# A change to a kernel

A Trainium2 kernel in raw Bass. Each change is traced through the code before it is run; then its result is given, and at the end why.

## The inputs

From the reference program:

~~~python
D_MODEL = 1024
BATCH = 1
SEQ = 1024
DEPTH = 1
D_MIX = D_MODEL
D_SGU = D_MIX // 2
SGU_GROUPS = 4
SGU_GROUP_DIM = D_SGU // SGU_GROUPS
CHUNK = 128
N_HEADS = 8
HEAD_DIM = (D_MIX - D_SGU) // N_HEADS
N_KV_HEADS = 2
GQA_GROUP = N_HEADS // N_KV_HEADS
ROT_DIM = HEAD_DIM // 4
ROPE_THETA = 500000.0
IDX_HEADS = 8
IDX_DIM = 64
TOPK_MAX = 256
Q_BLOCK = 128
D_FF = 4 * D_MODEL
EPS = 1e-6
COL_SIZES = (D_SGU, D_SGU,
             N_HEADS * HEAD_DIM,
             N_KV_HEADS * HEAD_DIM,
             N_KV_HEADS * HEAD_DIM,
             IDX_HEADS * IDX_DIM,
             IDX_DIM,
             IDX_HEADS)
D_IN = sum(COL_SIZES)
_first_inputs = first_inputs
_narrow_inputs = first_inputs
RWKV_WIDTH = D_MODEL // 2
RWKV_HEAD = 64
RWKV_HEADS = RWKV_WIDTH // RWKV_HEAD
DECAY_LORA = 64
AAA_LORA = 64
GATE_LORA = 128
LNX_EPS = 64e-5
DECAY_SCALE = math.exp(-0.5)
SSM_WIDTH = D_MODEL // 2
SSM_GROUP = 16
SSM_GROUPS = SSM_WIDTH // SSM_GROUP
SSM_STATE = 64
def setup_inputs(seed=0):
    out = dict(first_inputs(seed))
    for name, value in second_inputs(seed + 1).items():
        if name != "x":
            out[name + "_2"] = value
    return out
def setup_inputs(seed=0):
    import zlib
    import numpy as np
    out = dict(_drawn_inputs(seed))
    spreads = {}
    factors = {}
    for name, (base, spread) in spreads.items():
        noise = np.random.default_rng([zlib.crc32(name.encode()), seed]).standard_normal(out[name].shape)
        drawn = base * np.exp(spread * noise) if base else spread * noise
        out[name] = __import__('jax').numpy.asarray(drawn.astype(out[name].dtype))
    for name, factor in factors.items():
        out[name] = (out[name] * factor).astype(out[name].dtype)
    return out
~~~

## The kernel

This version passes the check below. Parts that the changes do not touch are left out, as marked.

~~~python
from contextlib import ExitStack
import numpy as np
import concourse.bass as bass
from concourse import mybir
P = 128
S = 1024
D = 1024
HALF = 512
KT = D // P
NT = S // P
D_SGU = 512
HEADS = 8
HD = 64
# ... lines 14 to 22 left out
RING = 4
EPS = 1e-6
LNX_EPS = 64e-5
DECAY_SCALE = float(np.exp(-0.5))
# ... lines 27 to 42 left out
    ("inv_freq", 1), ("eps", 1), ("lnx_eps", 1), ("minus_pi", 1),
]
COL_AT = {}
_n = 0
for _name, _k in COLS:
    COL_AT[_name] = (_n, _k)
# ... lines 49 to 55 stand in the diff
for _name, _k in CONSTS:
    CONST_AT[_name] = (_n, _k)
    _n += _k
N_CONSTS = _n
class Signal:
    def __init__(self, nc, ctx, name):
        self.sem = nc.alloc_semaphore(name) if ctx is None else ctx.enter_context(nc.semaphore(name))
# ... lines 63 to 67 left out
        self.sem, self.of, self.base, self.every = of.sem, of, base, every
    def at(self, count):
        return self.of.n + self.base + self.every * count
class Core:
    def __init__(self, nc, ctx, dram):
# ... lines 73 to 75 left out
        self.psum = ctx.enter_context(nc.psum_tensor("psum", [P, 8, HALF], F32))
        self.ring = self.sbuf(ctx, "weight_ring", [P, RING, KT * P])
# ... lines 78 to 82 left out
        self.slab_loaded = [self.flag(f"slab_loaded_{i}") for i in range(RING)]
        self.slab_used = self.flag("slab_used")
        self.slab_high = self.flag("slab_high")
        self.slab_split = self.flag("slab_split")
# ... lines 87 to 89 left out
        self.acc_free = self.flag("acc_free")
# ... lines 91 to 125 left out
    def stay_busy(self, pe, bank, times):
        for _ in range(times):
            pe.matmul(self.psum[:, bank, 0:P], self.const("ident"), self.const("ident"), start=True, stop=True)
# ... lines 129 to 135 left out
    def const(self, name):
        at, n = CONST_AT[name]
        return self.consts[:, at:at + n]
# ... lines 139 to 145 left out
    def wait(self, n=None):
# ... lines 147 to 150 left out
def split(dve, chain, x, high, low):
    sem, value = chain
    dve.tensor_copy(high, x).then_inc(sem, 1)
    dve.wait_ge(sem, value)
    return dve.tensor_tensor(out=low, in0=x, in1=high.bitcast(F32), op=ALU.subtract)
def round_tile(act, K, k, x, high):
    act.activation(high[:, k, :], x[:, k, :], ACT.Copy).then_inc(K.tile_high.sem, 1)
def rest_of_tile(dve, K, high0, k, x, high, low):
    dve.wait_ge(K.tile_high.sem, high0 + k + 1)
    dve.tensor_tensor(out=low[:, k, :], in0=x[:, k, :], in1=high[:, k, :].bitcast(F32), op=ALU.subtract) \
        .then_inc(K.tile_split.sem, 1)
def prefetch(sp, K, after, used0, total):
# ... lines 163 to 165 left out
    for last in range(total - RING, total):
        slot = last % RING
        sp.wait_ge(K.slab_used.sem, used0 + RING + last + 1)
        sp.dma_start(K.ring[:, slot, 0:cols], weights[slot]).then_inc(K.slab_loaded[slot].sem, 16)
def rms_norm(nc, K, ctx, src, tiles, out, gain, bias=None, add=None, size=None, eps="eps",
             side=None, store=None):
# ... lines 172 to 183 left out
                def _(sp):
                    if side:
                        sp.dma_start(side[0], side[1]).then_inc(K.load_done.sem, 16)
                        K.load_done.n += 16
                        sp.wait_ge(K.load_done.sem, K.load_done.n)
                    if store is not None:
                        for t in range(tiles):
                            sp.wait_ge(K.scaled.sem, scaled0 + t + 1)
                            sp.dma_start(store[:, t, :], out[:, t, :]).then_inc(K.store_done.sem, 16)
                        K.store_done.n += 16 * tiles
                        sp.wait_ge(K.store_done.sem, K.store_done.n)
            @block.scalar
            def _(act):
                for p in range(pairs):
                    if p >= 2:
                        act.wait_ge(K.sq_used.sem, used0 + p - 1)
                    act.activation(sq[:, p % 2, :], src[:, 2 * p, :], ACT.Square).then_inc(K.sq_ready.sem, 1)
                act.wait_ge(K.sq_used.sem, used0 + pairs)
                act.activation(root[:], K.psum[:, 4:6, :], ACT.Ln, scale=1.0 / size, bias=K.col(eps)) \
                    .then_inc(K.root_ready.sem, 1)
                act.wait_ge(K.root_ready.sem, root0 + 1)
                act.activation(root[:], root[:], ACT.Exp, scale=-0.5).then_inc(K.scale_ready.sem, 1)
                if bias is not None:
                    for t in range(tiles):
                        act.wait_ge(K.scaled.sem, scaled0 + t + 1)
                        ins = act.activation(out[:, t, :], out[:, t, :], ACT.Identity, bias=bias(t))
                        ins.then_inc(K.act_done.sem, 1)
            @block.tensor
            def _(pe):
                for p in range(pairs):
                    pe.wait_ge(K.pair_summed.sem, pair0 + p + 1)
                    for h in range(2):
                        mm = pe.matmul(K.psum[:, 4 + h, :], K.const("ones"),
                                       sq[:, p % 2, h * HALF:(h + 1) * HALF],
                                       start=(p == 0), stop=(p == pairs - 1))
                    mm.then_inc(K.sq_used.sem, 1)
# ... lines 220 to 240 left out
                def _(pool):
                    for t in range(1, tiles, 2):
                        pool.wait_ge(K.scaled.sem, scaled0 + t + 1)
                        pool.tensor_tensor(out=out[:, t, :], in0=src[:, t, :], in1=add[:, t, :], op=ALU.add)
# ... lines 245 to 255 left out
        def _(sp):
            for to, of in pairs:
                sp.dma_start(to, of).then_inc(K.load_done.sem, 16)
                K.load_done.n += 16
            sp.wait_ge(K.load_done.sem, K.load_done.n)
# ... lines 261 to 277 left out
def opening(nc, K, x, of, cos, sin, room, w_val):
    LATER = 2 * KT
    FIRST_BY_PE, ALTERNATE = KT + 1, 3
    psum = K.psum
    with ExitStack() as ctx:
# ... lines 283 to 291 left out
        used0, loaded0, load0 = K.slab_used.n + RING, [f.n for f in K.slab_loaded], K.load_done.n
        sq0, sq_used0, root0, dve0, act0, pe0 = (f.n for f in (K.sq_ready, K.sq_used, K.root_ready, K.dve_done,
                                                               K.act_done, K.pe_done))
        _, after = K.turn_of_ring()
# ... lines 296 to 303 left out
        def wait_slab(eng, s):
            eng.wait_ge(K.slab_loaded[s % RING].sem, loaded0[s % RING] + 16 * (s // RING + 1))
        with nc.Block() as block:
            @block.sync
            def _(sp):
# ... lines 309 to 314 left out
                for s in range(LATER):
                    if s >= RING:
                        wait_emptied(sp, s - RING)
                    sp.dma_start(K.ring[:, s % RING, :], K.dram["w_ada"][s]).then_inc(K.slab_loaded[s % RING].sem, 16)
                sp.dma_start(w_val, K.dram["w_val"]).then_inc(w_val_landed.sem, 16)
                weights, cols = after
                for slot in range(RING):
                    wait_emptied(sp, LATER - RING + slot)
                    sp.dma_start(K.ring[:, slot, 0:cols], weights[slot]).then_inc(K.slab_loaded[slot].sem, 16)
# ... lines 324 to 363 left out
            def _(dve):
                c = Chain(dve, K.dve_done)
                def add_slab(i):
# ... lines 367 to 369 left out
                    w = K.ring[:, s % RING, :]
# ... lines 371 to 380 left out
                c.step(dve.memset(quarter[:], float(np.pi / 2)))
# ... lines 382 to 385 left out
                reduce_angle(dve, c, sin[:], turns, angle, 0.0)
# ... lines 387 to 407 left out
            def _(act):
# ... lines 409 to 411 left out
                act.sem_inc(K.acc_free.sem, 2)
# ... lines 413 to 427 left out
                act.activation(cos[:], sin[:], ACT.Abs).then_inc(K.act_done.sem, 1)
                act.wait_ge(K.act_done.sem, act0 + 2)
                act.activation(cos[:], cos[:], ACT.Sin, scale=-1.0, bias=quarter[:]).then_inc(K.act_done.sem, 1)
                act.activation(sin[:], sin[:], ACT.Sin).then_inc(K.act_done.sem, 1)
                for h in range(2):
                    act.wait_ge(K.pe_done.sem, pe0 + 2 + h)
                    act.activation(row[:, h * HALF:(h + 1) * HALF], psum[0:1, 2 + h, :], ACT.Copy).then_inc(row_kept.sem, 1)
                for t in (1, 3, 5):
                    shifted(t)
        for f, many in ((landed[0], 16), (landed[1], 16), (K.load_done, 16), (K.slab_used, len(by_pe)), (K.sq_ready, KT),
                        (K.sq_used, KT), (K.pe_done, 4), (K.act_done, 4), (K.root_ready, 2), (row_kept, 2),
                        (w_val_landed, 16), (slab_added, len(by_dve))):
# ... lines 440 to 445 stand in the diff
    high, low = parts
    psum = K.psum
    used0, loaded0 = K.slab_used.n + RING, [f.n for f in K.slab_loaded]
    ahead, after = K.turn_of_ring()
    assert ahead
    with ExitStack() as ctx:
        w_high = K.sbuf(ctx, "weight_high", [P, 2, KT * P], F32R)
        w_low = K.sbuf(ctx, "weight_low", [P, 2, KT * P], F32R)
        turned = room[:, 0:2 * S].rearrange("p (a s) -> p a s", a=2)
        slots = [room[:, 2 * S:3 * S], room[:, 3 * S:4 * S], rot[:, N - 2, :], rot[:, N - 1, :]]
        landed = [K.shared_flag(f"landed_{n}") for n in range(4)]
        landed0 = [f.n for f in landed]
        mod_added, values_made, values_copied = K.shared_flag("mod_added"), K.pe_done, K.dve_done
        LATER = 4 * KT
        high0, split0, tile0, xhigh0, kept0 = K.slab_high.n, K.slab_split.n, K.tile_split.n, K.tile_high.n, K.acc_free.n + 2
        swapped, times_sin, times_cos, rotated = (
            K.flag(n).sem for n in ("rot_swapped", "rot_times_sin", "rot_times_cos", "rotated"))
        def two(bank):
            return psum[:, bank:bank + 2, :].rearrange("p b f -> p (b f)")
        def wait_used(eng, t):
            eng.wait_ge(K.slab_used.sem, used0 + t + 1)
        with nc.Block() as block:
            @block.sync
            def _(sp):
                def load(t):
                    sp.wait_ge(K.slab_split.sem, split0 + t - RING + 1)
                    sp.dma_start(K.ring[:, t % RING, :], weights[t]).then_inc(K.slab_loaded[t % RING].sem, 16)
                for q in range(4):
                    sp.dma_start(slots[q], K.dram["w_ada"][2 * KT + q]).then_inc(landed[q].sem, 16)
                load(RING)
                load(RING + 1)
                for t in range(N):
                    if t + 2 + RING < N:
                        load(t + 2 + RING)
                    for q in range(4 * t + 4, min(4 * t + 8, LATER)):
                        sp.wait_ge(mod_added.sem, mod_added.n + q - 3)
                        sp.dma_start(slots[q % 4], K.dram["w_ada"][2 * KT + q]).then_inc(landed[q % 4].sem, 16)
# ... lines 483 to 498 stand in the diff
                        pe.wait_ge(values_copied.sem, values_copied.n + n - 3)
                    for k in range(KT):
                        mm = pe.matmul(psum[:, 4 + n % 4, 0:136], x[:, k, n * P:(n + 1) * P], w_val[:, k, :],
                                       start=(k == 0), stop=(k == KT - 1))
                    mm.then_inc(values_made.sem, 1)
                for t in range(N):
# ... lines 505 to 510 stand in the diff
                        at = slice(k * P, (k + 1) * P)
                        for m, (w, v) in enumerate(((w_high, high), (w_high, low), (w_low, high))):
                            for h in range(2):
                                mm = pe.matmul(psum[:, 2 * (t % 2) + h, :], w[:, t % 2, at],
# ... lines 515 to 548 stand in the diff
                        .then_inc(rotated, 1)
                def copy_values(n):
                    dve.wait_ge(values_made.sem, values_made.n + n + 1)
                    dve.tensor_copy(val[:, n, :], psum[:, 4 + n % 4, 0:P])
                    dve.tensor_scalar(w_idx[:, n, :], psum[:, 4 + n % 4, P:P + HEADS], HEADS ** -0.5, None,
                                      op0=ALU.mult).then_inc(values_copied.sem, 1)
                def add_mod(q):
# ... lines 556 to 580 left out
    K.slab_high.n += N
    K.slab_split.n += N
    K.acc_free.n += N
    K.tile_high.n += KT
    for f, many in ((mod_added, LATER), (values_made, NT), (values_copied, NT)) + tuple((f, 16 * LATER // 4) for f in landed):
# ... lines 586 to 594 left out
def index_scores(nc, K, rot, w_idx, score, bits):
    QI, KI, BANKS, RELUS = 5, 9, 4, 3
    steps = [(b, h) for b in SCORED for h in range(HEADS)]
    with ExitStack() as ctx:
# ... lines 599 to 601 left out
        psum = K.psum
# ... lines 603 to 606 left out
        with nc.Block() as block:
            @block.tensor
            def _(pe):
                for i, (b, h) in enumerate(steps):
                    if i >= BANKS:
                        pe.wait_ge(relu_done, i - BANKS + 1)
                    rows, n = slice((h % 2) * HD, (h % 2 + 1) * HD), (b + 1) * P
                    for lo in range(0, n, HALF):
                        w = min(HALF, n - lo)
                        mm = pe.matmul(psum[:, 2 * (i % BANKS) + lo // HALF, 0:w],
                                       rot[rows, QI + h // 2, b * P:(b + 1) * P], rot[rows, KI, lo:lo + w],
                                       start=True, stop=True)
                    mm.then_inc(scores_ready, 1)
            @block.scalar
            def _(act):
                for i, (b, h) in enumerate(steps):
                    act.wait_ge(scores_ready, i + 1)
                    if i >= RELUS:
                        act.wait_ge(score_added, i - RELUS + 1)
                    n = (b + 1) * P
                    act.activation(relu[:, i % RELUS, 0:n], keys(2 * (i % BANKS), n), ACT.Relu, scale=HD ** -0.5) \
                        .then_inc(relu_done, 1)
            @block.vector
            def _(dve):
                for i, (b, h) in enumerate(steps):
                    n = (b + 1) * P
                    s, w = score[:, score_at(b):score_at(b) + n], w_idx[:, b, h:h + 1]
                    dve.wait_ge(relu_done, i + 1)
                    if h == 0:
                        ins = dve.tensor_scalar(s, relu[:, i % RELUS, 0:n], w, None, op0=ALU.mult)
                    else:
                        dve.wait_ge(score_added, i)
                        ins = dve.scalar_tensor_tensor(out=s, in0=relu[:, i % RELUS, 0:n], scalar=w, in1=s,
                                                       op0=ALU.mult, op1=ALU.add)
                    ins.then_inc(score_added, 1)
            @block.gpsimd
            def _(pool):
                for bit in range(31):
                    pool.memset(bits[:, 0, bit:bit + 1], (2 << bit) - 1)
                    pool.memset(bits[:, 1, bit:bit + 1], 1 << bit)
                pool.memset(score[:, 0:score_at(2)], 0.0).then_inc(causal_done, 1)
                pool.wait_ge(causal_done, 1)
                for b in (0, 1):
                    own = score[:, score_at(b) + b * P:score_at(b + 1)]
                    pool.affine_select(out=own, in_=own, pattern=[[-1, P]], compare_op=ALU.is_ge, fill=AWAY,
                                       base=0, channel_multiplier=1).then_inc(causal_done, 1)
                for a, b in enumerate(SCORED):
                    pool.wait_ge(score_added, HEADS * (a + 1))
                    own = score[:, score_at(b) + b * P:score_at(b + 1)]
                    pool.affine_select(out=own, in_=own, pattern=[[-1, P]], compare_op=ALU.is_ge, fill=FAR,
                                       base=0, channel_multiplier=1).then_inc(causal_done, 1)
GATED_SQUARES, GATED_SUM = (5, 6, 9), 0
def select_and_gate(nc, K, parts, merged, score, bits, rot, found):
# ... lines 660 to 668 left out
    ahead, after = K.turn_of_ring()
    assert ahead
    with ExitStack() as ctx:
# ... lines 672 to 676 left out
        w_high = K.sbuf(ctx, "weight_high", [P, 2, KT * P], F32R)
        w_low = K.sbuf(ctx, "weight_low", [P, 2, KT * P], F32R)
# ... lines 679 to 695 left out
        used0, loaded0, load0 = K.slab_used.n, [f.n for f in K.slab_loaded], K.load_done.n
# ... lines 697 to 705 left out
        with nc.Block() as block:
            @block.sync
            def _(sp):
                sp.dma_start(w[:], K.dram["w_spatial"]).then_inc(K.load_done.sem, 16)
                sp.dma_start(bias[:], K.dram["b_spatial"].broadcast_to([P, 4, P])).then_inc(K.load_done.sem, 16)
                for s in range(RING, slabs):
                    sp.wait_ge(K.slab_used.sem, used0 + s + 1)
                    sp.dma_start(K.ring[:, s % RING, :], K.dram["w_u"][s - RING]) \
                        .then_inc(K.slab_loaded[s % RING].sem, 16)
                prefetch(sp, K, after, used0, slabs)
            @block.tensor
            def _(pe):
                def tokens(n, k, first, last):
                    slot, cols, at = k // 2, slice(k % 2 * D_SGU, (k % 2 + 1) * D_SGU), slice(n * P, (n + 1) * P)
                    if n == 0:
                        if k < 4:
                            pe.wait_ge(slab_split, slot + 1)
                        else:
                            pe.wait_ge(K.slab_loaded[slot].sem, loaded0[slot] + 16)
# ... lines 725 to 741 left out
                def gate(t):
                    pe.wait_ge(K.slab_loaded[t].sem, loaded0[t] + 32)
# ... lines 744 to 748 left out
                    pe.wait_ge(slab_split, 2 + t + 1)
# ... lines 750 to 756 left out
                def mix(g):
                    if g == 0:
                        pe.wait_ge(mask_made, 4)
                        pe.wait_ge(normed, NT)
# ... lines 761 to 798 left out
            def _(act):
# ... lines 800 to 818 left out
                def round_slab(slot):
                    act.wait_ge(K.slab_loaded[slot].sem, loaded0[slot] + 16)
                    act.activation(w_high[:, slot, :], K.ring[:, slot, :], ACT.Copy).then_inc(slab_rounded, 1)
                def round_half(t):
                    act.wait_ge(K.slab_used.sem, used0 + RING + 2)
                    act.wait_ge(K.slab_loaded[t].sem, loaded0[t] + 32)
                    act.activation(half_of(t, w_high), K.ring[:, t, 0:HALF], ACT.Copy).then_inc(slab_rounded, 1)
# ... lines 826 to 854 left out
            def _(pool):
# ... lines 856 to 865 left out
                def rest_of_slab(slot):
                    pool.wait_ge(slab_rounded, slot + 1)
                    pool.tensor_tensor(out=w_low[:, slot, :], in0=K.ring[:, slot, :], in1=w_high[:, slot, :].bitcast(F32),
                                       op=ALU.subtract).then_inc(slab_split, 1)
                def rest_of_half(t):
                    pool.wait_ge(slab_rounded, 2 + t + 1)
                    pool.tensor_tensor(out=half_of(t, w_low), in0=K.ring[:, t, 0:HALF], in1=half_of(t, w_high).bitcast(F32),
                                       op=ALU.subtract).then_inc(slab_split, 1)
# ... lines 874 to 1038 left out
def attend(nc, K, rot, val, never, found, out, gated):
# ... lines 1040 to 1058 left out
    with ExitStack() as ctx:
# ... lines 1060 to 1063 left out
        turned = K.sbuf(ctx, "p_turned_sbuf", [P, 2, NT, 2, 4, P])
# ... lines 1065 to 1077 left out
        psum = K.psum
# ... lines 1079 to 1113 left out
        with nc.Block() as block:
# ... lines 1115 to 1222 left out
            def _(act):
# ... lines 1224 to 1232 left out
                def evict(a):
                    act.wait_ge(pv_ready, a + 1)
                    act.activation(y_t[:, a % 2, :], psum[:, VALUES + a % 2, :], ACT.Copy).then_inc(y_evicted, 1)
# ... lines 1236 to 1345 left out
def mix_and_ffn(nc, K, x_twin, room_twin, hid_twin, weights, x_from, w_up, w_down, gain, bias, first, x_dram, kept, out=None):
# ... lines 1347 to 1349 left out
    ahead, after = K.turn_of_ring()
# ... lines 1351 to 1353 left out
    psum = K.psum
    ones = K.const("ones")
    used0, loaded0 = K.slab_used.n + RING, [f.n for f in K.slab_loaded]
# ... lines 1357 to 1369 left out
        for _ in range(many):
# ... lines 1371 to 1386 left out
    for n, (what, _) in enumerate(steps):
# ... lines 1388 to 1391 left out
    with ExitStack() as ctx:
# ... lines 1393 to 1475 left out
        def wait_used(eng, n):
            if n < MIX:
                eng.wait_ge(K.slab_used.sem, used0 + n + 1)
            elif n == MIX:
                wait_product(eng, "p1", 0)
            else:
                wait_product(eng, "p2", n - MIX - 1)
# ... lines 1483 to 1501 left out
        def w_high(n):
            return parts_operand[:, (n % 2) * KT * P:(n % 2 + 1) * KT * P]
        def w_low(n):
# ... lines 1505 to 1510 left out
        with nc.Block() as block:
# ... lines 1512 to 1821 left out
            def _(act):
# ... lines 1823 to 1840 left out
                def round_w(n):
                    act.wait_ge(K.slab_loaded[n % RING].sem, landed(n))
                    wait(act, w_split, 2)
                    wait_used(act, n - 2)
                    act.activation(w_high(n), K.ring[:, n % RING, :], ACT.Copy).then_inc(w_rounded.sem, 1)
# ... lines 1846 to 2550 left out
def shift_and_features(nc, K, normed, h, parts, parts_dram, decay_dram, gate_dram, mag, s5_dram):
# ... lines 2552 to 2554 left out
    N = SHIFT_TILES + GATE_TILES
    psum = K.psum
    used0, loaded0 = K.slab_used.n + RING, [f.n for f in K.slab_loaded]
    high0, split0, tile0, xhigh0 = K.slab_high.n, K.slab_split.n, K.tile_split.n, K.tile_high.n
# ... lines 2559 to 2561 left out
    ahead, after = K.turn_of_ring()
# ... lines 2563 to 2580 left out
    with ExitStack() as ctx:
        def buf(name, shape):
            return K.sbuf(ctx, name, list(shape))
        w_high = K.sbuf(ctx, "weight_high", [P, 2, KT * P], F32R)
        w_low = K.sbuf(ctx, "weight_low", [P, 2, KT * P], F32R)
# ... lines 2586 to 2593 left out
        dt, are, small, em, theta, turns, cos, sin, half, t0, t1, nr, ar, ai, rden, cr, ci = (
# ... lines 2595 to 2641 left out
        def wait_used(eng, n):
            eng.wait_ge(K.slab_used.sem, used0 + n + 1)
# ... lines 2644 to 2680 left out
                    done(("before", j, g), dve.tensor_tensor(out=tmp[:, g, :], in0=run[:, g, :], in1=rate[:, g, :],
                                                             op=ALU.subtract))
# ... lines 2683 to 3116 left out
                    act.wait_ge(dve_sem, dve_at["before", j, g])
# ... lines 3118 to 3191 left out
def rwkv_chunks(nc, K, parts_dram, con, decay, y, bonus, gate, room, more_room, u_tokens, u_dram):
    H, LEVELS = HEADS, 4
    TURNS = 4
    with ExitStack() as ctx:
# ... lines 3196 to 3240 left out
        psum = K.psum
# ... lines 3242 to 3253 left out
        def bank_heads(bank, n=HD):
# ... lines 3255 to 3261 left out
        with nc.Block() as block:
            @block.sync
            def _(sp):
                sp.dma_start(parts[:, 0, 0:BETA_END], parts_dram[0, :, 0:BETA_END]).then_inc(loaded_even, 16)
                sp.dma_start(parts[:, 0, BETA_END:], parts_dram[0, :, BETA_END:]).then_inc(first_ends.sem, 16)
                for n in range(1, NT):
                    if n >= 2:
                        sp.wait_ge(rho_made, n - 1)
                    sp.dma_start(parts[:, n % 2], parts_dram[n]).then_inc(loaded[n % 2], 16)
                    if n == 1:
                        sp.dma_start(u_dram, u_tokens).then_inc(K.store_done.sem, 16)
                sp.wait_ge(K.store_done.sem, K.store_done.n + 16)
                for odd in range(2):
                    sp.wait_ge(loaded[odd], 16 * (NT // 2))
# ... lines 3276 to 3633 left out
                dve.scalar_tensor_tensor(out=centre[:], in0=K.const("head_ones"), scalar=-1.0 / HD,
                                         in1=K.const("ident"), op0=ALU.mult, op1=ALU.add).then_inc(centre_made, 1)
# ... lines 3636 to 3773 left out
            def _(pool):
                ident = K.const("ident")
# ... lines 3776 to 3818 left out
def u2_tokens(nc, K, parts, room, con, decay, decay_dram):
    high, low = parts
    used0, loaded0 = K.slab_used.n, [f.n for f in K.slab_loaded]
    ahead, after = K.turn_of_ring()
    assert ahead and WT == RING
    with ExitStack() as ctx:
        K.sbuf(ctx, "gates_under_way", [P, 2 * S - 18 * CH])
        w_high = K.sbuf(ctx, "u_weight_high", [P, WT, KT * P], F32R)
        K.sbuf(ctx, "table_under_way", [P, 7, S])
        w_low = K.sbuf(ctx, "u_weight_low", [P, WT, KT * P], F32R)
# ... lines 3829 to 3832 left out
        high0, split0, ready0, copied0 = K.slab_high.n, K.slab_split.n, K.pe_done.n, K.act_done.n
        with nc.Block() as block:
            @block.sync
            def _(sp):
                masks = K.dram["r_consts"][:, 0:N_R - S].rearrange("p (k t) -> p k t", t=P)
                chunk_decay = decay_dram.rearrange("k (j o) c -> o k j c", o=2)
                for f in gates_stored:
                    sp.wait_ge(f.sem, f.n)
                for half, rows in enumerate((slice(0, HD), slice(HD, P))):
                    for at, to in ((0, 2 - 2 * half), (2, 2 * half), (4, 4)):
                        many = 2 if at < 4 else N_MASKS - 4
                        sp.dma_start(con[rows, to:to + many], masks[rows, at:at + many, half * CH:(half + 1) * CH]) \
                            .then_inc(K.load_done.sem, 16)
                    sp.dma_start(decay[rows], chunk_decay[half]).then_inc(K.load_done.sem, 16)
                prefetch(sp, K, after, used0, WT)
                sp.wait_ge(table_stored.sem, table_stored.n + 16)
                sp.wait_ge(K.load_done.sem, load0 + 128)
            @block.vector
            def _(dve):
                for n in range(WT):
                    dve.wait_ge(K.slab_loaded[n].sem, loaded0[n] + 16)
                for k in range(KT):
                    at = slice(k * P, (k + 1) * P)
                    x = K.ring[:, :, at]
                    dve.tensor_copy(w_high[:, :, at], x).then_inc(K.slab_high.sem, 1)
                    dve.wait_ge(K.slab_high.sem, high0 + k + 1)
                    dve.tensor_tensor(out=w_low[:, :, at], in0=x, in1=w_high[:, :, at].bitcast(F32),
                                      op=ALU.subtract).then_inc(K.slab_split.sem, 1)
                dve.wait_ge(K.slab_split.sem, split0 + KT)
                dve.sem_inc(K.slab_used.sem, WT)
            @block.tensor
            def _(pe):
                K.stay_busy(pe, 7, 4)
                for k in range(KT):
                    pe.wait_ge(K.slab_split.sem, split0 + k + 1)
                    at = slice(k * P, (k + 1) * P)
                    for m in range(BLOCK):
                        j = BLOCK - 1 - m
                        for i, (x, w) in enumerate(((high, w_high), (high, w_low), (low, w_high))):
                            mm = pe.matmul(K.psum[:, m, :], x[:, k, j:S:BLOCK], w[:, :, at],
                                           start=(k == 0 and i == 0), stop=(k == KT - 1 and i == 2))
                        if k == KT - 1:
                            mm.then_inc(K.pe_done.sem, 1)
            @block.scalar
            def _(act):
                for m in range(BLOCK):
                    act.wait_ge(K.pe_done.sem, ready0 + m + 1)
                    act.activation(stage[:, :, m, :], K.psum[:, m, :].rearrange("p (n c) -> p n c", c=16), ACT.Copy) \
                        .then_inc(K.act_done.sem, 1)
# ... lines 3882 to 3890 left out
def rwkv_output(nc, K, out, y, parts, g_a, gate_dram, s5, s5_dram, u_dram):
    N, B = KT, BLOCK
    _, table, q, win_t, toeplitz = s5
# ... lines 3894 to 3896 left out
    psum = K.psum
    used0, loaded0 = K.slab_used.n + RING, [f.n for f in K.slab_loaded]
    high0, split0, tile0, xhigh0 = K.slab_high.n, K.slab_split.n, K.tile_split.n, K.tile_high.n
    free0, gated0, load0, pool0 = K.acc_free.n + 2, K.posted.n + 2, K.load_done.n, K.pool_done.n
    ahead, after = K.turn_of_ring()
    assert ahead
    LOADS = 2 + 2 * B
    with ExitStack() as ctx:
        w_high = K.sbuf(ctx, "weight_high", [P, 2, WT * P], F32R)
        w_low = K.sbuf(ctx, "weight_low", [P, 2, WT * P], F32R)
# ... lines 3907 to 3910 left out
        def wait_used(eng, n):
            eng.wait_ge(K.slab_used.sem, used0 + n + 1)
        with nc.Block() as block:
            @block.sync
            def _(sp):
# ... lines 3916 to 3918 left out
                for n in range(RING, N):
                    sp.wait_ge(K.slab_split.sem, split0 + n - RING + 1)
                    sp.dma_start(K.ring[:, n % RING, 0:WT * P], weights[n]).then_inc(K.slab_loaded[n % RING].sem, 16)
# ... lines 3922 to 3935 left out
            def _(pool):
                pool.wait_ge(K.tile_split.sem, tile0 + WT)
                pool.wait_ge(K.slab_split.sem, split0 + 2)
                pool.memset(toeplitz, 0.0).then_inc(K.pool_done.sem, 1)
            @block.tensor
            def _(pe):
                K.stay_busy(pe, 7, 4)
                for n in range(N):
                    pe.wait_ge(K.slab_split.sem, split0 + n + 1)
                    if n >= 2:
                        pe.wait_ge(K.acc_free.sem, free0 + n - 1)
# ... lines 3947 to 3957 left out
            def _(act):
                for k in range(WT):
                    round_tile(act, K, k, y, high)
                for n in range(N):
                    wait_used(act, n)
                    act.activation(out[:, n, :], banks(n).rearrange("p b f -> p (b f)"), ACT.Copy) \
                        .then_inc(K.acc_free.sem, 1)
            @block.vector
            def _(dve):
                def split_w(n):
                    dve.wait_ge(K.slab_loaded[n % RING].sem, loaded0[n % RING] + 16 * (n // RING + 1))
                    if n >= 2:
                        wait_used(dve, n - 2)
                    split(dve, (K.slab_high.sem, high0 + n + 1), K.ring[:, n % RING, 0:WT * P], w_high[:, n % 2, :],
                          w_low[:, n % 2, :]).then_inc(K.slab_split.sem, 1)
# ... lines 3973 to 3976 left out
                for n in range(N):
# ... lines 3978 to 3980 left out
                    dve.wait_ge(K.acc_free.sem, free0 + n + 1)
# ... lines 3982 to 3989 left out
def ssm_blocks(nc, K, s5, u, y):
    mag, table, q, win_t, toeplitz = s5
    N, B, QUADS = SSM_TILES, BLOCK, SSM_TILES // 4
    psum = K.psum
    with ExitStack() as ctx:
# ... lines 3995 to 4007 left out
        with nc.Block() as block:
            @block.vector
            def _(dve):
# ... lines 4011 to 4013 left out
                for four in range(QUADS):
# ... lines 4015 to 4029 left out
                    for o in range(2):
                        c.wait(at["turned", four] + 1 + o)
# ... lines 4032 to 4049 left out
            def _(pe):
# ... lines 4051 to 4059 left out
                def state_inputs(four):
                    pe.wait_ge(u_copied, 2 * four + 2)
                    if four >= 2:
                        pe.wait_ge(K.dve_done.sem, at["turned", four - 2])
# ... lines 4064 to 4148 left out
def combine(nc, K, ya, yb, ys, gate, gate_dram):
    N, ACCS, width = 2 * KT, 3, WT * P
    LAST = N - 1
    used0, accfree0, post0 = K.slab_used.n, K.acc_free.n + 2, K.posted.n + 2
    high0, split0, xhigh0, tile0 = K.slab_high.n, K.slab_split.n, K.tile_high.n, K.tile_split.n
    loaded0 = [f.n for f in K.slab_loaded]
    landed = [K.shared_flag(f"landed_{n}") for n in range(4)]
    landed0 = [f.n for f in landed]
    psum = K.psum
    weights = [K.dram["w_glu"][n // 2 + KT * (n % 2)] for n in range(N)]
    ahead, after = K.turn_of_ring()
# ... lines 4160 to 4164 left out
    with ExitStack() as ctx:
        stage = K.sbuf(ctx, "sigmoid", [P, 2, S])
        w_high = K.sbuf(ctx, "weight_high", [P, 2, width], F32R)
        w_low = K.sbuf(ctx, "weight_low", [P, 2, width], F32R)
# ... lines 4169 to 4173 left out
        with nc.Block() as block:
            @block.sync
            def _(sp):
                def load_gate(q):
                    sp.dma_start(gate[:, 2 * q:2 * q + 2, :], gate_dram[:, 2 * q:2 * q + 2, :]).then_inc(landed[q].sem, 16)
                load_gate(0)
                for n in range(RING, N):
                    if n % 2 == 0 and n < RING + 6:
                        load_gate((n - RING) // 2 + 1)
                    sp.wait_ge(K.slab_split.sem, split0 + n - RING + 1)
                    sp.dma_start(K.ring[:, n % RING, 0:width], weights[n]).then_inc(K.slab_loaded[n % RING].sem, 16)
                prefetch(sp, K, after, used0, N)
            @block.tensor
            def _(pe):
# ... lines 4188 to 4190 left out
                def slab(n):
                    if n >= ACCS:
                        pe.wait_ge(K.acc_free.sem, accfree0 + n - ACCS + 1)
                    pe.wait_ge(K.slab_split.sem, split0 + n + 1)
# ... lines 4195 to 4199 left out
                def first_slab():
                    for k in range(WT):
                        pe.wait_ge(K.tile_high.sem, xhigh0 + k + 1)
                        if k == 0:
                            pe.wait_ge(K.slab_high.sem, high0 + 1)
                        for h in range(2):
                            product(0, h, k, w_high, high, k == 0, False)
                        if k == 0:
                            pe.wait_ge(K.slab_split.sem, split0 + 1)
# ... lines 4209 to 4214 left out
                def last_slab():
                    pe.wait_ge(K.acc_free.sem, accfree0 + LAST - ACCS + 1)
                    pe.wait_ge(K.slab_split.sem, split0 + N)
# ... lines 4218 to 4229 left out
            def _(act):
                for k in range(WT):
                    round_tile(act, K, k, ys, high)
                for n in range(LAST):
                    t = n // 2
                    act.wait_ge(K.slab_used.sem, used0 + RING + n + 1)
                    if n % 2 == 0:
                        act.activation(halves(yb[:, t, :]), acc(n), ACT.Identity, bias=bias(t, 0)).then_inc(K.acc_free.sem, 1)
                    else:
                        if t >= 2:
                            act.wait_ge(K.posted.sem, post0 + t - 1)
                        act.activation(halves(stage[:, t % 2, :]), acc(n), ACT.Sigmoid, bias=bias(t, 1)) \
                            .then_inc(K.acc_free.sem, 1)
# ... lines 4243 to 4246 left out
                act.activation(stage[:, 1, HALF:S], acc(LAST)[:, 1, :], ACT.Sigmoid, bias=bias(KT - 1, 1)) \
                    .then_inc(K.acc_free.sem, 1)
            @block.vector
            def _(dve):
                def split_slab(n):
                    dve.wait_ge(K.slab_loaded[n % RING].sem, loaded0[n % RING] + 16 * (n // RING + 1))
                    if n >= 2:
                        dve.wait_ge(K.slab_used.sem, used0 + RING + n - 1)
                    split(dve, (K.slab_high.sem, high0 + n + 1), K.ring[:, n % RING, 0:width], w_high[:, n % 2, :],
                          w_low[:, n % 2, :]).then_inc(K.slab_split.sem, 1)
                def gate_value(t):
                    dve.wait_ge(landed[t // 2].sem, landed0[t // 2] + 16)
                    dve.wait_ge(K.acc_free.sem, accfree0 + 2 * t + 1)
# ... lines 4260 to 4270 left out
                for n in range(LAST):
# ... lines 4272 to 4275 left out
                    else:
                        dve.wait_ge(K.acc_free.sem, accfree0 + n + 1)
# ... lines 4278 to 4280 left out
                dve.wait_ge(K.acc_free.sem, accfree0 + N)
# ... lines 4282 to 4287 left out
def build(nc, dram):
    with ExitStack() as ctx:
        K = Core(nc, ctx, dram)
        full, narrow = KT * P, WT * P
        K.ring_order = [
            (dram["w_ada"], full), (dram["w_rot"], full), (dram["w_v"], full),
            (dram["w_out"], full), ([dram["w_shift"][t] for t in SHIFT_ORDER], full), (dram["w_u2"], full),
            (dram["w_rwkv_proj"], narrow), ([dram["w_glu"][n // 2 + KT * (n % 2)] for n in range(2 * KT)], narrow),
            (dram["w_out2"], full),
        ]
        K.passing = []
        x_t = dram["x"].rearrange("(t p) s -> p t s", p=P)
        merged, merged_operand = K.twin(ctx, "merged", [P, KT, S])
        with ExitStack() as proj:
            rot = K.sbuf(proj, "q_k_qi_ki", [P, 10, S])
# ... lines 4303 to 4307 left out
            with ExitStack() as inner:
                parts = K.pair(inner, "h", [P, KT, S])
                with ExitStack() as angles:
                    cos = K.sbuf(angles, "cos", [P, S])
                    sin = K.sbuf(angles, "sin", [P, S])
# ... lines 4313 to 4317 left out
            attend(nc, K, rot, val, score, found, merged[:, 4:8, :], merged[:, 0:4, :])
# ... lines 4319 to 4329 left out
        parts_dram = nc.dram_tensor("rwkv_parts", (NT, P, N_PARTS, WT, P), F32).ap()
# ... lines 4331 to 4370 left out
def slabs(w, kt):
    k, n = w.shape
    return np.ascontiguousarray(
# ... lines 4374 to 4377 left out
def columns(v):
    return np.asarray(v, np.float32).reshape(-1, P).T
def paired(w):
    return w.reshape(w.shape[:-1] + (2, 4, HD)).swapaxes(-3, -2).reshape(w.shape)
def shape_constants():
    a = np.zeros((P, N_CONSTS), np.float32)
    i = np.arange(P)
    def put(name, m):
        at, n = CONST_AT[name]
        a[:, at:at + n] = m
# ... lines 4388 to 4400 stand in the diff
    w_in, q0 = x["w_in"][0], 2 * D_SGU
    wq, wk = w_in[:, q0:q0 + 512], w_in[:, q0 + 512:q0 + 640]
    wval, wqi = w_in[:, q0 + 640:q0 + 768], w_in[:, q0 + 768:q0 + 1280]
    wki, wwi = w_in[:, q0 + 1280:q0 + 1344], w_in[:, q0 + 1344:q0 + 1352]
    w_rot = np.concatenate([paired(wq), wk, wqi, wki, wki], axis=1)
    inv = np.zeros(P, np.float32)
# ... lines 4407 to 4413 stand in the diff
        "g_pre_ffn": x["g_pre_ffn"], "g_post_ffn": x["g_post_ffn"], "norm1_g": x["norm1_g_2"],
        "mu": x["mu_shift_2"], "k_k": x["k_k_2"], "k_a": x["k_a_2"], "r_k": x["r_k_2"], "w0": x["w0_2"],
        "a0": x["a0_2"], "lnx_w": x["lnx_w_2"], "lnx_b": x["lnx_b_2"], "d_skip": x["d_skip_2"],
        "b_glu": x["b_glu_2"], "norm2_g": x["norm2_g_2"], "norm_f_g": x["norm_f_g_2"],
        "a_re": x["a_re_2"], "a_im": x["a_im_2"], "log_dt": np.repeat(x["log_dt_2"], HD, axis=-1),
        "inv_freq": inv, "eps": np.full(P, EPS), "lnx_eps": np.full(P, LNX_EPS), "minus_pi": np.zeros(P),
    }
    cols = np.concatenate([columns(vec[name]) for name, _ in COLS], axis=1)
    def by_token(w):
        return np.ascontiguousarray(w.reshape(KT, P, -1).transpose(1, 0, 2))
    out = {
        "cols": cols, "consts": shape_constants(), "x": np.ascontiguousarray(x["x"][0].T),
        "positions": x["positions"], "w_ada": x["w_ada"][0].reshape(KT, P, 6, D).transpose(2, 0, 1, 3).reshape(6 * KT, P, D), "w_u": slabs(w_in[:, 0:512], KT),
        "w_rot": slabs(w_rot, KT), "w_v": k_slabs(w_in[:, 512:1024], D_SGU),
        "w_val": by_token(np.concatenate([wval, wwi], axis=1)),
        "w_spatial": np.ascontiguousarray(x["w_spatial"][0].transpose(2, 0, 1)),
        "b_spatial": x["b_spatial"],
        "w_out": slabs(np.concatenate([x["w_out"][0][:512], paired(x["w_out"][0][512:].T).T]), KT),
# ... lines 4432 to 4434 left out
    return {k: np.ascontiguousarray(v) for k, v in out.items()}
def rwkv_constants():
    a = np.zeros((P, N_R), np.float32)
    r, c = np.arange(P)[:, None], np.arange(P)[None, :]
    same = r // CH == c // CH
    def put(name, m, i=0):
        at = R_AT[name][0] + i * m.shape[1]
        a[:, at:at + m.shape[1]] = m
    put("transposed", np.concatenate([-1.0 * (same & (r < c)), same & (r <= c), same & (r < c),
                                      same & (r <= c)], axis=1))
    put("minus_lower", -1.0 * (same & (r > c)))
    for i in range(6):
        n = 1 << i
        block = (r // (2 * n) == c // (2 * n)) & (r // n == c // n + 1)
        put("lower", block, i)
        put("upper", block.T, i)
    put("no_reset", np.broadcast_to(np.arange(S)[None, :] % CH != 0, (P, S)))
    return a
def state_rows(b):
    out = np.zeros((SSM_TILES, 2, HD, 2, 16), b.dtype)
# ... lines 4455 to 4457 left out
def lay_out_2(x):
    w_in = x["w_in_2"][0]
    up = np.zeros((P, 2, W2), np.float32)
    up[:, 0] = np.concatenate([x["w_decay_up_2"][0], x["w_aaa_up_2"][0]])
# ... lines 4462 to 4472 left out
def kernel(**inputs):
    import concourse.bacc as bacc
    from concourse.bass_utils import run_bass_kernel_spmd
    arrays = {f"in_{k}": v for k, v in lay_out({k: np.asarray(v) for k, v in inputs.items()}).items()}
# ... lines 4477 to 4484 left out
~~~

## The check

Each version is built for the chip and then run in the instruction-level simulator with its race detector on. The run must end, and the outputs must be finite and agree with the reference within bounds. A version can fail by a data race, a semaphore race, a deadlock, NaN or inf, wrong values, a read of memory that it has not written, or a refusal by the build. The simulator fills memory that was never written with NaN and refuses most reads of bytes that still belong to an earlier tile.

## Change 1, to the kernel above

~~~diff
--- before.py
+++ after.py
@@ -49,7 +49,7 @@
     _n += _k
 N_COLS = _n
 CONSTS = [
-    ("ident", 128), ("ones", 128), ("head_ones", 128), ("rope_swap", 128), ("t_ge_s", 128),
+    ("ident", 128), ("ones", 128), ("head_ones", 128), ("t_ge_s", 128),
 ]
 CONST_AT = {}
 _n = 0
@@ -440,6 +440,7 @@
             f.n += many
         for f in K.slab_loaded:
             f.n += 16 * LATER // RING
+PARTNER = [i + 8 if i < 8 else i - 8 if i < 16 else i for i in range(32)]
 def rotated_product(nc, K, x, parts, rot, cos, sin, room, val, w_idx, w_val):
     N = 10
     weights = K.dram["w_rot"]
@@ -483,16 +484,6 @@
                 prefetch(sp, K, after, K.slab_used.n, N)
             @block.tensor
             def _(pe):
-                def swap(t):
-                    pe.wait_ge(K.acc_free.sem, kept0 + t + 1)
-                    if t >= 2:
-                        pe.wait_ge(times_sin, t - 1)
-                    else:
-                        pe.wait_ge(values_copied.sem, values_copied.n + NT)
-                    for h in range(2):
-                        mm = pe.matmul(psum[:, 4 + 2 * (t % 2) + h, :], K.const("rope_swap"),
-                                       rot[:, t, h * HALF:(h + 1) * HALF], start=True, stop=True)
-                    mm.then_inc(swapped, 1)
                 pe.wait_ge(K.shared_flag("w_val_landed").sem, K.shared_flag("w_val_landed").n)
                 for n in range(NT):
                     if n >= 4:
@@ -505,6 +496,7 @@
                     pe.wait_ge(K.slab_split.sem, split0 + t + 1)
                     if t >= 2:
                         pe.wait_ge(K.acc_free.sem, kept0 + t - 1)
+                        pe.wait_ge(swapped, t - 1)
                     for k in range(KT):
                         if t == 0:
                             pe.wait_ge(K.tile_split.sem, tile0 + k + 1)
@@ -515,34 +507,49 @@
                                                v[:, k, h * HALF:(h + 1) * HALF], start=(k == 0 and m == 0),
                                                stop=(k == KT - 1 and m == 2))
                     mm.then_inc(K.slab_used.sem, 1)
-                    if t:
-                        swap(t - 1)
-                swap(N - 1)
+                pe.wait_ge(swapped, N - 1)
                 K.stay_busy(pe, 0, 24)
             @block.scalar
             def _(act):
+                def round_w(t):
+                    act.wait_ge(K.slab_loaded[t % RING].sem, loaded0[t % RING] + 16 * (t // RING + 1))
+                    act.activation(w_high[:, t % 2, :], K.ring[:, t % RING, :], ACT.Copy).then_inc(K.slab_high.sem, 1)
+                round_w(0)
                 for k in range(KT):
                     round_tile(act, K, k, x, high)
+                round_w(1)
                 for t in range(N):
                     wait_used(act, t)
                     if t == N - 2:
                         act.wait_ge(mod_added.sem, mod_added.n + LATER)
                     act.activation(rot[:, t, :], two(2 * (t % 2)), ACT.Copy).then_inc(K.acc_free.sem, 1)
+                    if t + 2 < N:
+                        round_w(t + 2)
+            @block.gpsimd
+            def _(pool):
+                for t in range(N - 1):
+                    pool.wait_ge(K.acc_free.sem, kept0 + t + 1)
+                    pool.tensor_tensor(out=rot[:, t, :], in0=rot[:, t, :], in1=cos[:], op=ALU.mult).then_inc(times_cos, 1)
             @block.vector
             def _(dve):
                 def split_w(t):
-                    dve.wait_ge(K.slab_loaded[t % RING].sem, loaded0[t % RING] + 16 * (t // RING + 1))
+                    dve.wait_ge(K.slab_high.sem, high0 + t + 1)
                     if t >= 2:
                         wait_used(dve, t - 2)
-                    split(dve, (K.slab_high.sem, high0 + t + 1), K.ring[:, t % RING, :], w_high[:, t % 2, :], w_low[:, t % 2, :]) \
-                        .then_inc(K.slab_split.sem, 1)
+                    dve.tensor_tensor(out=w_low[:, t % 2, :], in0=K.ring[:, t % RING, :],
+                                      in1=w_high[:, t % 2, :].bitcast(F32), op=ALU.subtract).then_inc(K.slab_split.sem, 1)
                 def rotate(t):
-                    dve.wait_ge(swapped, t + 1)
+                    wait_used(dve, t)
                     if t >= 2:
                         dve.wait_ge(rotated, t - 1)
-                    dve.tensor_tensor(out=turned[:, t % 2, :], in0=two(4 + 2 * (t % 2)), in1=sin[:], op=ALU.mult) \
+                    dve.stream_shuffle(turned[:, t % 2, :], two(2 * (t % 2)), PARTNER).then_inc(swapped, 1)
+                    dve.wait_ge(swapped, t + 1)
+                    dve.tensor_tensor(out=turned[:, t % 2, :], in0=turned[:, t % 2, :], in1=sin[:], op=ALU.mult) \
                         .then_inc(times_sin, 1)
-                    dve.tensor_tensor(out=rot[:, t, :], in0=rot[:, t, :], in1=cos[:], op=ALU.mult).then_inc(times_cos, 1)
+                    if t == N - 1:
+                        dve.wait_ge(K.acc_free.sem, kept0 + t + 1)
+                        dve.wait_ge(times_cos, t)
+                        dve.tensor_tensor(out=rot[:, t, :], in0=rot[:, t, :], in1=cos[:], op=ALU.mult).then_inc(times_cos, 1)
                     dve.wait_ge(times_sin, t + 1)
                     dve.wait_ge(times_cos, t + 1)
                     dve.tensor_tensor(out=rot[:, t, :], in0=rot[:, t, :], in1=turned[:, t % 2, :], op=ALU.add) \
@@ -4388,13 +4395,6 @@
     put("ident", np.eye(P))
     put("ones", np.ones((P, P)))
     put("head_ones", i[:, None] // HD == i[None, :] // HD)
-    swap = np.zeros((P, P))
-    for m in range(P):
-        if m % HD < 8:
-            swap[m + 8, m] = -1.0
-        elif m % HD < 16:
-            swap[m - 8, m] = 1.0
-    put("rope_swap", swap)
     put("t_ge_s", i[None, :] >= i[:, None])
     return a
 def lay_out(x):
@@ -4407,7 +4407,7 @@
     freq = (500000.0 ** (-np.arange(0, 16, 2, dtype=np.float64) / 16)).astype(np.float32)
     for p in range(P):
         if p % HD < 16:
-            inv[p] = freq[p % 8]
+            inv[p] = freq[p % 8] * (-1 if p % HD < 8 else 1)
     vec = {
         "c": x["c"], "b_ada": x["b_ada"], "g_pre_mix": x["g_pre_mix"], "g_sgu_v": x["g_sgu_v"],
         "g_out_sgu": x["g_out_sgu"], "g_out_attn": paired(x["g_out_attn"]), "g_post_mix": x["g_post_mix"],
~~~

### Trace

1. Hunks in order.
 - `CONSTS` loses `rope_swap`.
 - `PARTNER` is added, a 32-entry map.
 - PE loses `swap(t)`, its waits and its writes to banks 4-7.
 - PE gains `pe.wait_ge(swapped, t - 1)` for t >= 2.
 - The PE tail becomes `pe.wait_ge(swapped, N - 1)` before `stay_busy(pe, 0, 24)`.
 - ACT gains `round_w`, writing `w_high` and incrementing `slab_high`.
 - A gpsimd block multiplies `rot` by `cos` for t = 0..8.
 - DVE `split_w` keeps only the subtraction.
 - `rotate` shuffles straight from banks `2*(t%2)` into `turned`, then multiplies in place by `sin`.
 - Host code drops the swap matrix and negates `inv` for p % 64 < 8.

2. Does the shuffle give the old matrix's result? The old column m < 8 took -rot[m+8]; columns 8..15 took +rot[m-8]. `PARTNER` takes i+8 and i-8 within 32 partitions, and the sign moves to `sin` through the negated frequency. Partitions 0-15 and 64-79 lie at the start of quadrants 0 and 2. In quadrants 1 and 3 the map also swaps, but `inv` is 0 there, so the sine is 0 and the added term vanishes. `cos` is made from `ACT.Abs` of the reduced angle, so a sign change leaves it alone. The body of `reduce_angle` is left out; `Abs` followed by quarter minus that value points to a signed range.

3. Are the weight halves ordered? `round_w(0)` waits for slab 0, then ACT rounds eight x tiles, then runs `round_w(1)`. In the loop `round_w(t + 2)` follows `wait_used(act, t)`, so the matmuls of t have finished with `w_high[:, t % 2]`. For slab 2 that is `slab_used` at used0+1. DVE subtracts after `slab_high` reaches high0+t+1 and after `wait_used(dve, t - 2)`. The ring slot is reloaded on `slab_split`, which follows both the rounding and the subtraction. Ten increments of `slab_high` match `K.slab_high.n += N`.

4. Can ACT and DVE now wait on each other? ACT's copy t = 8 waits for all 32 `mod_added`. `round_w(9)` is issued in trip t = 7, before that wait, so DVE's `split_w(9)` is not held behind it. The old `rotate(8)` already needed ACT's copy 8, through `swap(8)`, so the unseen DVE order had to finish the modulation first. No cycle appears in the printed lines.

5. Pool and `rot`. Pool waits `acc_free` >= kept0+t+1, the count made by ACT's copy t, before it reads `rot[:, t, :]`. Both operands are SBUF, as GpSimd requires. For t = 8 the staged `w_ada` in that row is gone, since copy 8 waited for `mod_added`. DVE adds after `times_cos` >= t+1. At t = 9 DVE itself increments `times_cos`, after waiting for 9, which Pool's nine increments must have reached; the two sources are ordered.

6. `turned`. Shuffle t = 2 writes slot 0 after `rotated` >= 1, made by the addition of t = 0. The in-place multiplication waits on `swapped` >= t+1, and the addition on `times_sin`. The same-engine hazards have semaphores.

7. PSUM reuse inside the loop. For t = 2 PE rewrites banks 0-1 after `acc_free` >= kept0+1 (copy 0) and `swapped` >= 1 (shuffle 0). At t = 9 it waits kept0+8 (copies 0..7) and `swapped` >= 8, before writing banks 2-3. Both readers of each reused pair are covered here.

8. The PE tail. t = 8 accumulates in banks 0-1, t = 9 in banks 2-3. After t = 9 PE waits only `pe.wait_ge(swapped, N - 1)`, value 9, meaning shuffles 0..8 are done. Then `stay_busy(pe, 0, 24)` writes `psum[:, 0, 0:128]`. ACT's copy 8, `act.activation(rot[:, t, :], two(2 * (t % 2)), ACT.Copy)`, reads bank 0 too, and raises `acc_free` to kept0+9. Who waits for that on PE's behalf? The deleted `swap(8)` and `swap(9)` did, with kept0+9 and kept0+10. Now PE's highest `acc_free` wait is kept0+8.

9. Could copy 8 be ordered indirectly? `swapped` = 9 comes from shuffle 8, which waits `slab_used` for t = 8 and `rotated` >= 7, that is rotate(6). The preceding rotate(7) waits `times_cos` >= 8, hence Pool's t = 7 and ACT's copy 7. PE's `slab_split` wait for slab 9 leads back to `round_w(9)`, issued after copy 7 and before copy 8. No printed edge reaches copy 8. ACT's copy 8 is moreover held by its `mod_added` wait, which shuffle 8 does not carry. The DVE main loop is partly left out; nothing printed there supplies the edge. So PE writes bank 0 while nothing orders ACT's read of it.

10. A second look at the same banks: ACT's copy t and DVE's shuffle t both start on `wait_used(..., t)` and read the same two banks, with neither waiting for the other, for every t. The Trainium skill's PSUM page says that two engines on one bank and quadrant at once collide, reads against reads included. This is a bank conflict on the first trip, t = 0, if the detector counts reads. Before the change DVE read banks 4-7 instead.

11. Remaining places. `CONST_AT` is recomputed from the shorter list and `put` follows it; no printed use of `rope_swap` remains. `stream_shuffle` reads PSUM in fp32 and writes SBUF, and VectorE may read PSUM. Banks 4-7 now hold only the value products.

12. Weighing. The arithmetic and most handshakes hold. Two PSUM orderings do not: ACT and DVE read one bank pair together from t = 0, and the final `stay_busy` writes bank 0 with no wait for ACT's copy of t = 8. The second is an unordered write and read on any schedule, whether or not read pairs are counted. A data race on PSUM is expected to be reported first.

Verdict before the run: it fails with a data race (chance of passing: 8 in 100).

### Result

The version failed with a data race.

~~~text
PsumBankConflict: PSUM bank conflict (core 0): DVE READ(psum) and the earlier Activation READ(psum) both use PSUM bank 0, partitions 0-31, and nothing orders them: the earlier instruction is Activation instruction #47 and engine DVE is only synchronized with Activation instructions through #46.
Prior Instruction I-1061 : ACT Activation wait:S[mod_added]>=32 out=[dt.float32@q_k_qi_ki_set+8192:[[10240, 128], [1, 1024]]] in=[dt.float32@psum_set:[[4096, 128], [1, 1024]], 0, 1, 0] func=ActivationFunctionType.Copy  update:S[acc_free]++1
Current Instruction I-1311 : DVE StreamShuffle wait:S[rotated]>=7 out=[dt.float32@score_set:[[4608, 128], [1, 1024]]] in=[dt.float32@psum_set:[[4096, 128], [1, 1024]]] mask=(8, 9, 10, 11, 12, 13, 14, 15, 0, 1, 2, 3, 4, 5, 6, 7, 16, 17, 18, 19, 20, 21, 22, 23, 24, 25, 26, 27, 28, 29, 30, 31)  update:S[rot_swapped]++1
~~~

## Trying a fix

Step 10 found this fault. The message pairs ACT's copy of t = 8 (I-1061, `mod_added` >= 32) with the shuffle of t = 8 (I-1311, `rotated` >= 7), both reading bank 0. `rotate` must wait for copy t; its signal then also orders step 8's tail.

~~~diff
--- before.py
+++ after.py
@@ -541,4 +541,5 @@
                 def rotate(t):
                     wait_used(dve, t)
+                    dve.wait_ge(K.acc_free.sem, kept0 + t + 1)
                     if t >= 2:
                         dve.wait_ge(rotated, t - 1)
~~~

Each shuffle now follows ACT's copy of its bank pair, t = 9 included, and PE's wait for `swapped` of 9 now implies copy 8 before bank 0 is written. No count changes. The risk is a cycle through copy 8's `mod_added` wait, but the old `rotate(8)` needed that copy too. What remains is a hidden later fault, such as wrong sines from the left-out `reduce_angle`, so a pass is likely. Chance of passing: 87 in 100.

The patched version passed the check.

The pass confirms that waiting for ACT's copy removes the conflict and that no cycle or wrong sine was hidden behind it; the patched version was not run on a chip. The patch cures the fault and gives up only the overlap of the shuffle with the copy of the same tile, which the bank rule forbids in any case. The later `acc_free` wait under `if t == N - 1:` is now redundant. No run tested the tail of step 8 alone.

## Why change 1 failed

The deciding rule is the message's and also the Trainium skill's PSUM page: two engines may not use one bank and quadrant at once, reads included. That page measured ScalarE and VectorE reads colliding with errors and wrong data, so overlap on a chip would harm the run.

Before the change DVE read PE's swap in banks 4 to 7, which PE wrote only after ACT's copy had raised `acc_free`.

The trace in hindsight. The forecast was right, and step 10 named the shared read that the run reported; step 12 rested the forecast on that read and on `stay_busy` together.

Step 10, "neither waiting for the other, for every t", and step 12, "together from t = 0", do not agree with the run: the first reported conflict is t = 8. Step 10's "bank conflict on the first trip, t = 0, if the detector counts reads" is false too, since the detector counts reads and reported none there. Step 9 held the reason, that `round_w(9)` lies between copies 7 and 8, but step 10 did not use it: `split_w(t + 2)` waits for `round_w(t + 2)`, which follows copy t, and there is no `round_w(10)`. The DVE loop that calls `split_w` is left out, so how earlier trips were ordered stays likely.

The fault of steps 8 and 9, `stay_busy(pe, 0, 24)` against copy 8, was not reported, because the run stopped at the shuffle. In the patched version PE's wait for `swapped` covers it.

To carry over. When an engine is changed to read an accumulator bank that another engine also evicts, find the wait that orders the two reads. Check the last trips separately, where a prefetch step such as `round_w(t + 2)` stops and its incidental ordering stops too.
